# A change to a kernel

A Trainium2 kernel in raw Bass. Each change is traced through the code before it is run; then its result is given, and at the end why.

## The inputs

From the reference program:

~~~python
D_MODEL = 1024
BATCH = 1
SEQ = 1024
DEPTH = 2
DEC_BATCH = 1
DEC_SEQ = 64
PAST_LEN = 256
CHUNK = 64
Q_BLOCK = 128
N_EVEN = (DEPTH + 1) // 2
N_ODD = DEPTH // 2
HEAD_DIM = 64
H_A = 4
DK_A = HEAD_DIM
DV_A = 2 * HEAD_DIM
H_B = 8
DK_B = HEAD_DIM
H_C = D_MODEL // HEAD_DIM
C_PAST_CHUNKS = 8
C_BAND_PAST = C_PAST_CHUNKS * CHUNK
REL_CLIP = 256
D_FF = 4 * D_MODEL
NORM_EPS = 1e-6
A_QK = H_A * 2 * DK_A
A_V = H_A * DV_A
B_QK = H_B * DK_B
D_IN_EVEN = 2 * A_QK + A_V + 3 * B_QK + H_B
D_MIX = A_V + B_QK
NEG_INF = -1e30
kernel_name = 'hybrid_streaming_encoder_step'
_drawn_inputs = setup_inputs
def setup_inputs(seed: int = 0) -> dict:
    key = jax.random.key(seed)
    ks = jax.random.split(key, 32)
    def nrm(k, shape, scale=1.0):
        return scale * jax.random.normal(k, shape, jnp.float32)
    w_c = min(C_BAND_PAST, PAST_LEN)
    return {
        'x_prompt': nrm(ks[0], (BATCH, SEQ, D_MODEL)),
        'x_sample': nrm(ks[1], (DEC_BATCH, DEC_SEQ, D_MODEL)),
        'cache_a_k': nrm(ks[2], (N_EVEN, DEC_BATCH, PAST_LEN, H_A, 2 * DK_A)),
        'cache_a_v': nrm(ks[3], (N_EVEN, DEC_BATCH, PAST_LEN, H_A, DV_A)),
        'cache_b_k': nrm(ks[4], (N_EVEN, DEC_BATCH, PAST_LEN, H_B, DK_B)),
        'cache_b_v': nrm(ks[5], (N_EVEN, DEC_BATCH, PAST_LEN, H_B, DK_B)),
        'cache_b_logf': jax.nn.log_sigmoid(2.0 + nrm(ks[6], (N_EVEN, DEC_BATCH, PAST_LEN, H_B), 0.5)),
        'cache_c_k': nrm(ks[7], (N_ODD, DEC_BATCH, w_c, H_C, HEAD_DIM)),
        'cache_c_v': nrm(ks[8], (N_ODD, DEC_BATCH, w_c, H_C, HEAD_DIM)),
        'w_in_even': nrm(ks[9], (N_EVEN, D_MODEL, D_IN_EVEN), D_MODEL ** -0.5),
        'b_forget': 2.0 + nrm(ks[10], (N_EVEN, H_B), 0.1),
        'lam_q1': nrm(ks[11], (N_EVEN, DK_A), 0.1),
        'lam_k1': nrm(ks[12], (N_EVEN, DK_A), 0.1),
        'lam_q2': nrm(ks[13], (N_EVEN, DK_A), 0.1),
        'lam_k2': nrm(ks[14], (N_EVEN, DK_A), 0.1),
        'subln_g': 1.0 + nrm(ks[15], (N_EVEN, DV_A), 0.05),
        'w_out_even': nrm(ks[16], (N_EVEN, D_MIX, D_MODEL), D_MIX ** -0.5),
        'w_in_odd': nrm(ks[17], (N_ODD, D_MODEL, 3 * D_MODEL), D_MODEL ** -0.5),
        'rel_bias': nrm(ks[18], (N_ODD, H_C, 2 * REL_CLIP + 1), 0.5),
        'w_out_odd': nrm(ks[19], (N_ODD, D_MODEL, D_MODEL), D_MODEL ** -0.5),
        'g_pre_mix': 1.0 + nrm(ks[20], (DEPTH, D_MODEL), 0.05),
        'g_post_mix': 1.0 + nrm(ks[21], (DEPTH, D_MODEL), 0.05),
        'g_pre_ffn': 1.0 + nrm(ks[22], (DEPTH, D_MODEL), 0.05),
        'g_post_ffn': 1.0 + nrm(ks[23], (DEPTH, D_MODEL), 0.05),
        'w_ffn_up': nrm(ks[24], (DEPTH, D_MODEL, D_FF), D_MODEL ** -0.5),
        'w_ffn_down': nrm(ks[25], (DEPTH, D_FF, D_MODEL), D_FF ** -0.5),
    }
def setup_inputs(seed=0):
    import zlib
    import numpy as np
    out = dict(_drawn_inputs(seed))
    spreads = {}
    factors = {}
    for name, (base, spread) in spreads.items():
        noise = np.random.default_rng([zlib.crc32(name.encode()), seed]).standard_normal(out[name].shape)
        drawn = base * np.exp(spread * noise) if base else spread * noise
        out[name] = __import__('jax').numpy.asarray(drawn.astype(out[name].dtype))
    for name, factor in factors.items():
        out[name] = (out[name] * factor).astype(out[name].dtype)
    return out
~~~

## The kernel

This version passes the check below. Parts that the changes do not touch are left out, as marked.

~~~python
import concourse.bass as bass
from concourse import mybir
from contextlib import ExitStack, contextmanager
P = 128
D_MODEL, D_FF = 1024, 4096
KT_D = D_MODEL // P
N_PROMPT, N_SAMPLE, N_CACHE = 1024, 64, 256
TOK = N_PROMPT + N_SAMPLE
CHUNKS = [(0, 384), (384, 384), (768, 320)]
GROUPS = 8
FF_GROUPS = 8
KCOLS = N_PROMPT + N_CACHE + N_SAMPLE
# ... lines 13 to 36 left out
NEG = -1e30
# ... lines 38 to 54 left out
    def __init__(self, kind, layer, reps, per, units=0, att="", g0=0, proj=False, f=0, last=False, nxt=0):
        self.kind, self.layer, self.reps, self.per = kind, layer, reps, per
        self.units = units
        self.att, self.g0, self.proj = att, g0, proj
        self.f, self.last, self.nxt = f, last, nxt
        self.base, self.unit, self.loaded = {}, 0, 0
# ... lines 61 to 63 left out
        return sum(len(slot) for slot in self.slots[:max(s, 0)])
# ... lines 65 to 71 left out
        return max(k1 for k1 in self.blocks(self.spot(k)[0]) if k1 == k or self.tile(k1) // 4 == self.tile(k) // 4)
# ... lines 73 to 93 left out
FROM_ONE = ("S", "ttr", "T", "tA", "tD", "pv", "oe", "oa", "ot", "ost")
def make_sections():
# ... lines 96 to 112 left out
    for layer in (0, 1):
# ... lines 114 to 125 left out
        for f, reps in ((0, 1), (1, FF_GROUPS - 2), (FF_GROUPS - 1, 1)):
            last = f == FF_GROUPS - 1
            nxt = 4 if not last else 3 if layer == 0 else 0
            per = add(dict(D=36, evD=36, uhi=12, um=12, uu=12, whi=4 + nxt, wlo=4 + nxt), quad, stage_loads(range(nxt)))
            out.append(Section("FF", layer, reps, per, units=8, f=f, last=last, nxt=nxt))
    base, unit, loaded = add(dict(whi=4, wlo=4), quad, {name: 1 for name in FROM_ONE}), 0, 4
    for s in out:
        s.base, s.unit, s.loaded = dict(base), unit, loaded
# ... lines 134 to 139 left out
def section(kind, layer, last=False):
    return next(s for s in SECTIONS if s.kind == kind and s.layer == layer and (not last or s.last))
NORMS = {0: dict(pre=("pre_mix", 0)), 1: dict(post=("post_mix", 0), pre=("pre_ffn", 0)),
         2: dict(post=("post_ffn", 0), pre=("pre_mix", 1)), 3: dict(post=("post_mix", 1), pre=("pre_ffn", 1)),
         4: dict(post=("post_ffn", 1))}
JOBS = [(n, c, part) for n in range(5)
        for c, part in (((0, "post"), (0, "pre"), (1, "post"), (2, "post"), (1, "pre"), (2, "pre")) if n % 2 else
                        ((0, "post"), (1, "post"), (0, "pre"), (2, "post"), (1, "pre"), (2, "pre"))) if part in NORMS[n]]
GAINS = [(which, layer) for which in ("pre_mix", "post_mix", "pre_ffn", "post_ffn") for layer in (0, 1)]
def nth_of(n, c, part):
    return [j for j in JOBS if j[2] == part].index((n, c, part))
AFTER_OUT = {
    "act": dict(post_rq=(-7.3, 1.3, 5.5), pre_hi0=(-5.75, 2.75, 7.4), pre_sq0=(-5.25, 3.25, 7.9), pre_hi1=(-4.8, 3.7, 8.4),
# ... lines 153 to 159 stand in the diff
    "act": dict(post_rq=(1.05, 6.05, 11), pre_hi0=(2.5, 7.1, 12.5), pre_sq0=(2.9, 7.2, 12.9), pre_hi1=(3.5, 7.9, 13.5),
# ... lines 161 to 173 stand in the diff
def norm_pieces(engine, n, start, end):
    plan = AT_END if n == 4 else AFTER_OUT if n % 2 else AFTER_FF
    at = [(t, c, what) for what, ticks in plan[engine].items() for c, t in enumerate(ticks)]
    return [(c, what) for t, c, what in sorted(at) if start <= t < end]
SQUARES = {1: 2 * KT_D, 2: 3 * KT_D, 3: 2 * KT_D, 4: 3 * KT_D}
def squares_at(n, t=0):
    return sum(SQUARES[k] for k in range(1, n)) + t
# ... lines 181 to 187 left out
def build_program(nc, x_in, w_in, gains_in, subg_in, bf_in, lam_in, kcache, vcache, logf_cache, alibi, rel_bias,
# ... lines 189 to 192 left out
    with ctx:
# ... lines 194 to 202 left out
        XH, XL = own("XH", [P, 8 * TOK], f32r), own("XL", [P, 8 * TOK], f32r)
# ... lines 204 to 206 left out
        ident, mean = own("ident", [P, P]), own("mean", [P, P])
# ... lines 208 to 215 left out
        stats = own("stats", [P, 14])
# ... lines 217 to 220 left out
        XRES, _ = place("XRES", r, [P, 8 * TOK])
        U, _ = place("U", r, [P, 8 * TOK], f32r)
        ACC, z = place("ACC", r + xb, [P, 8 * TOK])
# ... lines 224 to 227 left out
        TS, _ = place("TS", z2, [P, 2, 384])
# ... lines 229 to 245 left out
        ZF, _ = place("ZF", f0, [8, KCOLS])
        FA, _ = place("FA", f0 + KCOLS * 4, [8, KCOLS])
        LF, f1 = place("LF", f0 + 4 * N_PROMPT * 4, [8, KCOLS])
# ... lines 249 to 253 left out
        NC, _ = place("NC", f0 - KCOLS * 4, [8, KCOLS])
# ... lines 255 to 261 left out
        ps = ctx.enter_context(nc.psum_tensor("ps", [P, 8, 512], f32))
        def semaphore(name):
            return ctx.enter_context(nc.semaphore("s_" + name))
        names = ("D evA evD "
# ... lines 266 to 269 left out
                 "ms rs on2 ot oa "
                 "ost os0 os1 os2 os3 ohi olo o7h o7l "
                 "uhi um uu").split()
# ... lines 273 to 279 stand in the diff
            if not isinstance(value, int) or value > 0:
                eng.wait_ge(sem[name], value)
        @contextmanager
# ... lines 283 to 288 left out
        def ct(buf, c, k, n=1):
            o, w = CHUNKS[c]
            return buf[:, 8 * o + k * w:8 * o + (k + n) * w]
        def gain(which, k):
            j = KT_D * GAINS.index(which) + k
            return G[:, j:j + 1]
# ... lines 295 to 298 left out
            eng.wait_ge(sem["rf"], JOBS.index((n, 2, "pre")) + 1)
# ... lines 300 to 327 left out
            sp.dma_start(G[:, :], gains_in).then_inc(sem["gain"], 16)
# ... lines 329 to 332 left out
            sp.dma_start(ct(XRES, 0, 4, 4), x_in[:, h:2 * h]).then_inc(sem["xi0"], 16)
# ... lines 334 to 351 left out
                        sp.wait_ge(sem["ps"], 3)
# ... lines 353 to 430 left out
                sp.wait_ge(sem["ya"], k // 2 + 1)
                sp.dma_start(y_out[:, 8 * o + k * w:8 * o + (k + 2) * w], ct(ACC, 2, k, 2)).then_inc(sem["yst"], 16)
            sp.wait_ge(sem["yst"], 64)
# ... lines 434 to 447 left out
            def norm(n, c, what):
                o, w = CHUNKS[c]
                cols = slice(8 * o, 8 * (o + w))
                if what == "post_load" and n in (2, 4):
                    pool.wait_ge(sem["D"], section("FF", n // 2 - 1, True).at(None, "D", 12 + (8 * (c + 1) if n == 2 else 0)))
                    pool.wait_ge(sem[f"xst{c}"], 16 * (n - 1))
                    dst = ct(XRES, c, 0, 8) if n == 2 else ct(XH, c, 0, 8).bitcast(f32)
                    pool.dma_start(dst, x_scr[n - 2][:, cols]).then_inc(sem[f"xl{c}"], 16)
                elif what == "post_a1":
                    pool.wait_ge(sem["xs"], 2 * nth_of(n, c, "post") + 2)
                    pool.wait_ge(sem[f"xl{c}"], 16 * n)
                    pool.tensor_tensor(ct(ACC, c, 4, 4), ct(XH, c, 4, 4).bitcast(f32), ct(ACC, c, 4, 4), ALU.subtract).then_inc(sem["xu"], 1)
                elif what == "post_store":
                    pool.wait_ge(sem["xu"], 2 * nth_of(n, c, "post") + 2)
                    if n == 4:
                        pool.dma_start(y_out[:, cols], ct(ACC, c, 0, 8)).then_inc(sem[f"xst{c}"], 16)
                    else:
                        pool.dma_start(x_scr[n - 1][:, cols], ct(XRES, c, 0, 8)).then_inc(sem[f"xst{c}"], 16)
# ... lines 466 to 471 left out
                pool.wait_ge(sem["sqo"], squares_at(n, t + 1))
                if first:
                    pool.tensor_copy(PSO[:, o:o + w], SQ[:, t % 2, 0:w]).then_inc(sem["sum"], 1)
                else:
                    pool.wait_ge(sem["sum"], squares_at(n, t))
                    pool.tensor_tensor(PSO[:, o:o + w], PSO[:, o:o + w], SQ[:, t % 2, 0:w], ALU.add).then_inc(sem["sum"], 1)
# ... lines 478 to 481 left out
            pool.wait_ge(sem["ps"], 3)
# ... lines 483 to 493 left out
                            pool.wait_ge(sem["flogf"], 2)
# ... lines 495 to 531 left out
                            pool.wait_ge(sem["S"], sec.at(None, "S"))
# ... lines 533 to 562 left out
        def _(act):
# ... lines 564 to 568 left out
            def norm(n, c, what):
                w = CHUNKS[c][1]
                h = int(what[-1]) if what[-1].isdigit() else 0
                if what.endswith("rq"):
                    j, cols = JOBS.index((n, c, what[:-3])), slice(CHUNKS[c][0], CHUNKS[c][0] + w)
                    act.wait_ge(sem["sta"], j + 1)
                    act.activation(RB[:, cols], ps[:, 6 + j % 2, 0:w], ACT.Abs_reciprocal_sqrt, bias=eps[:, 0:1], scale=2.0).then_inc(sem["zr"], 1)
                    act.wait_ge(sem["zr"], j + 1)
                    wait(act, "rf", j - 1)
                    act.activation(ZZH[:, j % 2, 0:w], RB[:, cols], ACT.Square).then_inc(sem["zs"], 1)
                    return
                if n == 0:
                    act.wait_ge(sem["gain"], 16)
                    act.wait_ge(sem["x0h" if (c, h) == (0, 0) else f"xi{c}"], 16)
                else:
                    act.wait_ge(sem["xu"], 2 * nth_of(n, c, "post") + h + 1)
                if what[:-1] == "pre_sq":
                    act.activation(ct(ACC, c, 4 * h, 4), ct(XRES, c, 4 * h, 4), ACT.Square).then_inc(sem["sqx"], 1)
                else:
                    for k in range(4 * h, 4 * h + 4):
                        ins = act.activation(ct(XH, c, k), ct(XRES, c, k), ACT.Copy, scale=gain(NORMS[n]["pre"], k))
                    ins.then_inc(sem["hh"], 1)
# ... lines 591 to 593 left out
            def square(n, t, src):
                wait(act, "sum", squares_at(n, t - 1))
# ... lines 596 to 600 left out
            act.activation(stats[:, 13:14], mean[:, 0:1], ACT.Copy)
            act.wait_ge(sem["gain"], 16)
            act.wait_ge(sem["x0q"], 16)
            for k in range(2):
                ins = act.activation(ct(XH, 0, k), ct(XRES, 0, k), ACT.Copy, scale=gain(("pre_mix", 0), k))
            ins.then_inc(sem["hq"], 1)
            act.wait_ge(sem["ld0"], 16)
            act.copy(WH[0][:, 0:4 * P], WS[0][:, 0:4 * P]).then_inc(sem["wha"], 1)
            act.wait_ge(sem["x0h"], 16)
            for k in range(2, 4):
# ... lines 611 to 617 stand in the diff
            norm(0, 0, "pre_sq1")
            hi_unit(first, None, 3, 3, 2, 0)
            norm(0, 1, "pre_hi0")
            norm(0, 1, "pre_hi1")
            norm(0, 1, "pre_sq0")
            norm(0, 1, "pre_sq1")
            norm(0, 0, "pre_rq")
            norm(0, 2, "pre_hi0")
            norm(0, 2, "pre_hi1")
            norm(0, 2, "pre_sq0")
            norm(0, 2, "pre_sq1")
            norm(0, 1, "pre_rq")
            act.wait_ge(sem["rbias"], 16)
            act.activation(RB1[:, 383:767], RB0[:, 129:513][:, ::-1], ACT.Copy, scale=-1.0).then_inc(sem["rel"], 1)
            act.activation(RB1[:, 767:768], RB0[:, 128:129], ACT.Copy, scale=-1.0).then_inc(sem["rel"], 1)
            act.activation(RB1[:, 0:383], RB0[:, 512:513].to_broadcast([16, 383]), ACT.Copy, scale=-1.0).then_inc(sem["rel"], 1)
            norm(0, 2, "pre_rq")
            act.wait_ge(sem["const"], 80)
            for sec in SECTIONS:
                if sec.kind == "T0":
                    if sec.layer == 0:
                        hi_unit(sec, None, 0, 0, 1, sec.at(None, "D", 9))
                        act.wait_ge(sem["lamdot"], 2)
                        act.activation(LP[:, :], LP[:, :], ACT.Exp).then_inc(sem["lamexp"], 1)
                        act.wait_ge(sem["fabs"], 1)
                        act.activation(FA[:, 0:TOK], FA[:, 0:TOK], ACT.Exp, scale=-1.0).then_inc(sem["fexp"], 1)
# ... lines 644 to 654 stand in the diff
                        norms_over(act, sec)
                        act.wait_ge(sem["lam"], 1)
                        act.wait_ge(sem["evD"], sec.base["evD"] - 2)
                        act.copy(Qh[:, 0:TOK], QT[:, :]).then_inc(sem["qkhi"], 1)
                        act.wait_ge(sem["evD"], sec.base["evD"] - 1)
                        act.wait_ge(sem["kc"], sec.base["kc"])
                        before = SECTIONS[SECTIONS.index(sec) - 1]
# ... lines 662 to 665 left out
                    with runs(act, sec) as i:
# ... lines 667 to 673 left out
                        def empty_turned(k):
# ... lines 675 to 678 left out
                            for dst, src in turned(kind, sec.order[k], sec.tile(k), 0):
                                ins = act.copy(dst, src)
# ... lines 681 to 692 left out
                        def last_output_hi(c):
                            t0, w = CHUNKS[c]
# ... lines 695 to 740 left out
                                    act.wait_ge(sem["S"], sec.at(i, "S", 18))
# ... lines 742 to 776 left out
                        square(1 + 2 * sec.layer, t, ps[:, (t + 2) % 6, 0:w]).then_inc(sem["sqo"], 1)
# ... lines 778 to 785 left out
                else:
                    with runs(act, sec) as i:
# ... lines 788 to 798 left out
                        def gains(t):
                            for v in (2 * t, 2 * t + 1):
                                act.wait_ge(sem["sqo"], squares_at(2 + 2 * sec.layer, v + 1))
                                acc = ct(ACC, t // 4, v % 8)
# ... lines 803 to 810 left out
                                square(2 + 2 * sec.layer, v, ct(ACC, c, v % 8)).then_inc(sem["sqo"], 1)
# ... lines 812 to 823 left out
        def _(dve):
            def factor(j, c, k):
                w = CHUNKS[c][1]
                return ps[:, 6 + j % 2:7 + j % 2, 0:w].to_broadcast([P, k, w])
            def norm(n, c, what):
                part, step = what.split("_")
# ... lines 830 to 832 left out
                if step == "red0":
                    dve.wait_ge(sem["sqx"], 2 * nth_of(n, c, "pre") + 2)
                    dve.tensor_tensor(ct(ACC, c, 0, 4), ct(ACC, c, 0, 4), ct(ACC, c, 4, 4), ALU.add).then_inc(sem["tr"], 1)
                elif step == "red1":
                    k = nth_of(n, c, "pre")
                    dve.wait_ge(sem["tr"], 2 * k + 1)
                    dve.tensor_tensor(ct(ACC, c, 0, 2), ct(ACC, c, 0, 2), ct(ACC, c, 2, 2), ALU.add).then_inc(sem["tr"], 1)
                    if k:
                        dve.wait_ge(sem["sta"], [m for m, job in enumerate(JOBS) if job[2] == "pre"][k - 1] + 1)
                    dve.wait_ge(sem["tr"], 2 * k + 2)
                    dve.tensor_tensor(PSX[:, 0:w], ct(ACC, c, 0), ct(ACC, c, 1), ALU.add).then_inc(sem["ps"], 1)
                elif step == "st":
                    dve.wait_ge(sem["zs"], j + 1)
                    bank = ps[:, 6 + j % 2, 0:w]
                    dve.scalar_tensor_tensor(out=bank, in0=bank, scalar=0.5 * EPS, in1=ZZH[:, j % 2, 0:w],
                                             op0=ALU.add, op1=ALU.mult).then_inc(sem["nu"], 1)
# ... lines 849 to 866 stand in the diff
                    dve.wait_ge(sem["gn"], 24 + 8 * c + 4 * h + 4)
                    acc = ct(ACC, c, 4 * h, 4).rearrange("p (k w) -> p k w", k=4)
                    dve.tensor_tensor(acc, acc, factor(j, c, 4), ALU.mult).then_inc(sem["xs"], 1)
                elif n == 4 and step in ("a0", "a1"):
                    h, k0 = int(step[1]), nth_of(n, c, "post")
                    dve.wait_ge(sem["xs"], 2 * k0 + h + 1)
                    dve.wait_ge(sem[f"xl{c}"], 16 * n)
                    dve.tensor_tensor(ct(ACC, c, 4 * h, 4), ct(XH, c, 4 * h, 4).bitcast(f32), ct(ACC, c, 4 * h, 4), ALU.subtract).then_inc(sem["xu"], 1)
                elif step in ("x0", "x1"):
                    h, k0 = int(step[1]), nth_of(n, c, "post")
                    dve.wait_ge(sem["rf"], j + 1)
                    if n % 2:
                        dve.wait_ge(sem["evA"], section("OUT", n // 2).at(None, "evA", (0, 12, 16)[c]))
                    else:
                        dve.wait_ge(sem["gn"], 24 * (n // 2 - 1) + 8 * c + 4 * h + 4)
                    if n % 2 and c == 0:
                        for k in range(4 * h, 4 * h + 4):
                            ins = dve.scalar_tensor_tensor(out=ct(ACC, c, k), in0=oc0(k), scalar=gain(NORMS[n]["post"], k),
                                                           in1=ps[:, 6 + j % 2, 0:w], op0=ALU.mult, op1=ALU.mult)
                    else:
                        acc = ct(ACC, c, 4 * h, 4).rearrange("p (k w) -> p k w", k=4)
                        ins = dve.tensor_tensor(acc, acc, factor(j, c, 4), ALU.mult)
                    ins.then_inc(sem["xs"], 1)
                    dve.wait_ge(sem["xs"], 2 * k0 + h + 1)
                    dve.wait_ge(sem[f"xl{c}"], 16 * n)
                    dve.tensor_tensor(ct(XRES, c, 4 * h, 4), ct(XRES, c, 4 * h, 4), ct(ACC, c, 4 * h, 4), ALU.subtract).then_inc(sem["xu"], 1)
                elif step in ("lo", "lo0", "lo1"):
                    for h in range(2) if step == "lo" else (int(step[2]),):
                        dve.wait_ge(sem["hh"], 2 * nth_of(n, c, "pre") + h + 1)
                        for k in range(4 * h, 4 * h + 4):
                            ins = dve.scalar_tensor_tensor(out=ct(XL, c, k), in0=ct(XRES, c, k), scalar=gain(NORMS[n]["pre"], k),
                                                           in1=ct(XH, c, k).bitcast(f32), op0=ALU.mult, op1=ALU.subtract)
                        ins.then_inc(sem["hl"], 1)
            def norm_at(n, tick):
                for c, what in norm_pieces("dve", n, tick, tick + 1):
                    norm(n, c, what)
            def last_squares(n):
                o, w = CHUNKS[2]
                dve.wait_ge(sem["sqo"], squares_at(n, 24))
                dve.tensor_tensor(PSX[:, 0:w], SQ[:, 0, 0:w], SQ[:, 1, 0:w], ALU.add).then_inc(sem["fin"], 1)
                dve.wait_ge(sem["fin"], n // 2)
                dve.wait_ge(sem["sum"], squares_at(n, 22))
                dve.tensor_tensor(PSO[:, o:o + w], PSO[:, o:o + w], PSX[:, 0:w], ALU.add).then_inc(sem["sum"], 2)
            def scaled(n, c):
                dve.wait_ge(sem["rf"], JOBS.index((n, c, "pre")) + 1)
            def empty_qkv(c, u, bank):
                t0, w = CHUNKS[c]
                if u == 0:
                    dve.scalar_tensor_tensor(out=QT[:, t0:t0 + w], in0=bank[:, 0:w], scalar=0.125, in1=RB[:, t0:t0 + w],
                                             op0=ALU.mult, op1=ALU.mult).then_inc(sem["evD"], 1)
                elif u == 1 and c < 2:
                    dve.scalar_tensor_tensor(out=KT[:, t0:t0 + w], in0=bank[:, 0:w], scalar=-1.0, in1=RB[:, t0:t0 + w],
                                             op0=ALU.mult, op1=ALU.mult).then_inc(sem["evD"], 1)
                elif u == 1:
                    dve.scalar_tensor_tensor(out=KT[:, t0:N_PROMPT], in0=bank[:, 0:N_PROMPT - t0], scalar=-1.0, in1=RB[:, t0:N_PROMPT],
# ... lines 922 to 929 left out
            dve.wait_ge(sem["gain"], 16)
            def low_weights(n, u):
                dve.wait_ge(sem["whi"], n + 1)
                wait(dve, "wlo", n)
                dve.tensor_tensor(WL[u][:, :], WS[STAGE[u]][:, :], WH[u][:, :].bitcast(f32), ALU.subtract).then_inc(sem["wlo"], 1)
            def statistics(c, what):
                for step in what.split():
                    norm(0, c, "pre_" + step)
            def low_first(k0):
                dve.wait_ge(sem["hh" if k0 else "hq"], 1)
                for k in range(k0, k0 + 2):
                    ins = dve.scalar_tensor_tensor(out=ct(XL, 0, k), in0=ct(XRES, 0, k), scalar=gain(("pre_mix", 0), k),
                                                   in1=ct(XH, 0, k).bitcast(f32), op0=ALU.mult, op1=ALU.subtract)
                ins.then_inc(sem["hl" if k0 else "lq"], 1)
                half = slice(2 * k0 * P, 2 * k0 * P + 4 * P)
                dve.wait_ge(sem["whi" if k0 else "wha"], 1)
                dve.tensor_tensor(WL[0][:, half], WS[0][:, half], WH[0][:, half].bitcast(f32), ALU.subtract)\
# ... lines 947 to 953 stand in the diff
            low_weights(3, 3)
            statistics(1, "lo0 lo1 red0 red1")
            statistics(0, "st")
            statistics(2, "lo")
            dve.wait_ge(sem["const"], 80)
            dve.tensor_scalar(subg[:, :], subg[:, :], 1.0 - LAM_INIT, None, ALU.mult).then_inc(sem["lam"], 1)
            for sec in SECTIONS:
                if sec.kind == "T0" and sec.layer == 0:
                    def empty_start(s):
                        c = s // 4
                        t0, w = CHUNKS[c]
# ... lines 965 to 981 left out
                    for k in range(2):
                        dve.tensor_tensor_reduce(out=LQ[:, 2 * k, :], in0=LQ[:, 2 * k, :], in1=LQ[:, 2 * k + 1, :],
                                                 scale=1.0, scalar=0.0, op0=ALU.mult, op1=ALU.add,
# ... lines 985 to 987 left out
                    dve.tensor_scalar(ZF[:, 0:TOK], ZF[:, 0:TOK], bF[:, 0:1], None, ALU.add).then_inc(sem["fz"], 1)
                    dve.wait_ge(sem["fz"], 1)
                    dve.scalar_tensor_tensor(out=FA[:, 0:TOK], in0=ZF[:, 0:TOK], scalar=-1.0, in1=ZF[:, 0:TOK],
                                             op0=ALU.mult, op1=ALU.max).then_inc(sem["fabs"], 1)
                    low_weights(sec.loaded, 0)
                    empty_start(9)
                    dve.wait_ge(sem["lamexp"], 1)
                    dve.tensor_tensor(nlam[:, :], LP[:, 1:2], LP[:, 0:1], ALU.subtract).then_inc(sem["lam"], 1)
# ... lines 996 to 1005 stand in the diff
                            dve.wait_ge(sem["D"], sec.at(None, "D", s + 1))
                            scaled(2, s // 3)
                            empty_qkv(s // 3, s % 3, ps[:, s % 6, :])
                    def pieces(c, what):
# ... lines 1010 to 1016 stand in the diff
                    pieces(2, "post_x0")
                    empty_next(1)
                    pieces(2, "post_x1 pre_lo0 pre_lo1")
                    pieces(1, "pre_red0 pre_red1")
                    empty_next(2)
# ... lines 1022 to 1030 stand in the diff
                        dve.wait_ge(sem["flogf"], 2)
                        dve.wait_ge(sem["zz"], 1)
                        dve.tensor_tensor_scan(NC[:, t0:t1], ZZ[:, t0:t1], LF[:, t0:t1], 0.0, ALU.add, ALU.add).then_inc(sem["fscan"], 1)
                    def low_queries(n):
                        dve.wait_ge(sem["qkhi"], n)
                        dve.tensor_tensor(Ql[:, 0:TOK], QT[:, :], Qh[:, 0:TOK].bitcast(f32), ALU.subtract).then_inc(sem["qklo"], 1)
                    def low_keys(n):
                        dve.wait_ge(sem["qkhi"], n)
                        dve.tensor_tensor(Kl[:, :], KT[:, :], Kh[:, :].bitcast(f32), ALU.subtract).then_inc(sem["qklo"], 1)
                    if sec.g0 % GROUPS == 0:
# ... lines 1041 to 1043 left out
                        low_queries(sec.base.get("qkhi", 0) + 1)
                        low_keys(sec.base.get("qkhi", 0) + 2)
                        dve.wait_ge(sem["D"], sec.base["D"])
# ... lines 1047 to 1055 stand in the diff
                        def scores(k, m):
                            _, _, n, b0 = block_of(kind, sec.order[k])
                            s, o = sec.spot(k)[0], P * sec.tile(k)
                            q, bank, at = sec.score(k, m), 2 + 2 * m + o // 512, o % 512
                            dve.wait_ge(sem["ttr"], sec.at(i, "ttr", 2 * k + m))
                            dve.wait_ge(sem["S"], sec.at(i, "S", 2 * sec.bank_until(k) + m + 1))
                            dve.memset(hold[:, :], 0.0)
                            nb = banks_of(n)
                            dve.tensor_tensor_reduce(
                                out=PR[:, s % 2, m, o:o + n].rearrange("p (b w) -> p b w", b=nb), in0=ps[:, bank:bank + nb, at:at + n // nb],
                                in1=BIAS[:, 0 if kind == "A" else m, b0:b0 + n].rearrange("p (b w) -> p b w", b=nb), scale=1.0, scalar=3.0e38,
                                op0=ALU.add, op1=ALU.min, accum_out=NM[:, q:q + 1]).then_inc(sem["ttr"], 1)
                        def empty_turned(k):
# ... lines 1069 to 1071 left out
                            for dst, src in turned(kind, sec.order[k], sec.tile(k), 1):
                                ins = dve.tensor_copy(dst, src)
# ... lines 1074 to 1140 left out
                        for s in range(len(sec.slots) + 2):
# ... lines 1142 to 1169 left out
                            if not sec.proj and s in (4, 8, 10):
                                c = (s - 3) // 3
                                t0, w = CHUNKS[c]
                                dve.wait_ge(sem["o7h"], sec.at(i, "o7h", c + 1))
                                dve.tensor_tensor(ct(XL, c, 7), OT[:, t0:t0 + w], ct(XH, c, 7).bitcast(f32), ALU.subtract)\
# ... lines 1175 to 1183 left out
                            if sec.proj and s == len(sec.slots):
                                low_unit(1)
                                if kind != "A":
# ... lines 1187 to 1192 stand in the diff
                        wait(dve, "red", 3 * sec.layer + (0, 2, 1, 0, 0)[k])
                        out = ct(ACC, 0, 0, k) if k > 1 else PSO[:, 0:CHUNKS[0][1]]
                        dve.tensor_tensor(out, ct(ACC, 0, 0, k), ct(ACC, 0, k, k), ALU.add).then_inc(sem["red"], 1)
                    for t in range(16):
                        norm_at(1 + 2 * sec.layer, t - OUT_TICK)
                        if t >= 12:
                            low_weights(sec.loaded + t - 8, t - 12)
                elif sec.kind == "FF":
                    with runs(dve, sec) as i:
                        for t in range(12):
# ... lines 1203 to 1213 left out
                            dve.tensor_tensor(TS[:, t % 2, 0:w], TU[:, t % 2, 0:w], TU[:, t % 2, 0:w], ALU.mult).then_inc(sem["um"], 1)
                            dve.wait_ge(sem["um"], sec.at(i, "um", t + 1))
                            dve.wait_ge(sem["uhi"], sec.at(i, "uhi", t + 1))
                            dve.tensor_tensor(ct(U, c, 4 + u), TS[:, t % 2, 0:w], ct(U, c, u).bitcast(f32), ALU.subtract)\
# ... lines 1218 to 1220 left out
                        for t in range(12):
                            c, u = t // 4, t % 4
                            w = CHUNKS[c][1]
                            for v in (2 * t, 2 * t + 1):
                                dve.wait_ge(sem["D"], sec.at(i, "D", 12 + v + 1))
                                acc = ct(ACC, c, 2 * u + v % 2)
                                if sec.f == 0:
                                    dve.tensor_copy(acc, ps[:, v % 6, 0:w]).then_inc(sem["evD"], 1)
# ... lines 1229 to 1238 stand in the diff
                        for tick in range(NORM_ON, LAST_TICK + 1):
                            norm_at(4, tick)
        @block.tensor
        def _(pe):
            def norm(n, c, what):
                part, step = what.split("_")
                w, j = CHUNKS[c][1], JOBS.index((n, c, part))
                if step == "stat":
                    if part == "post":
                        src = PSO[:, CHUNKS[c][0]:CHUNKS[c][0] + w]
                        if n % 2 and c == 0:
                            pe.wait_ge(sem["red"], 3 * (n // 2 + 1))
                        else:
                            pe.wait_ge(sem["sum"], squares_at(n, (0, 12, 16)[c] if n % 2 else 8 * (c + 1)))
                    else:
                        src = PSX[:, 0:w]
                        pe.wait_ge(sem["ps"], nth_of(n, c, "pre") + 1)
                    if j >= 2 and JOBS[j - 2][2] == "post":
                        pe.wait_ge(sem["xs"], 2 * nth_of(*JOBS[j - 2]) + 2)
                    else:
                        wait(pe, "rf", j - 1)
                    pe.matmul(ps[:, 6 + j % 2, 0:w], mean[:, :], src, start=True, stop=True).then_inc(sem["sta"], 1)
# ... lines 1261 to 1268 left out
            def step(bank, c, slot, n=None, tick=None):
                for m in range(N_MM):
                    if n is not None and m % 6 == 0:
                        norm_until(n, tick - 1 + m / N_MM)
                    ins = product(bank, CHUNKS[c][1], c, slot, 0, m, XH, KT_D, (XL, 0))
# ... lines 1274 to 1278 left out
                pe.wait_ge(sem["hl"], 2 * nth_of(n, c, "pre") + 2)
# ... lines 1280 to 1282 left out
            for sec in SECTIONS:
                if sec.kind == "T0":
                    if sec.layer == 0:
                        at = {(2, 12): 0, (6, 0): 1, (8, 0): 2}
                        for s in range(12):
# ... lines 1288 to 1290 left out
                            elif s >= 6:
# ... lines 1292 to 1294 left out
                            for m in range(N_MM):
                                if (s, m) in at:
                                    norm(0, at[s, m], "pre_stat")
                                if (s, m) == (0, 0):
                                    pe.wait_ge(sem["lq"], 1)
                                    pe.wait_ge(sem["wla"], 1)
                                elif (s, m) == (0, 6):
# ... lines 1302 to 1307 stand in the diff
                                if (s, m) == (11, 0):
                                    pe.wait_ge(sem["rf"], 3)
                                ins = product(ps[:, s % 6 if s < 11 else 7, :], CHUNKS[c][1], c, u, 0, m, XH, KT_D, (XL, 0))
                            ins.then_inc(sem["D"], 1)
                    for s in range(9 if sec.layer == 1 else 0):
# ... lines 1313 to 1318 left out
                        if s == 8:
                            norm_until(2, NORM_ON + 8, 0.25)
                            pe.wait_ge(sem["rf"], JOBS.index((2, 1, "pre")) + 1)
# ... lines 1322 to 1324 left out
                elif sec.kind == "ATT":
                    kind = sec.att
                    if sec.g0 % GROUPS == 0:
                        pe.wait_ge(sem["rf"], JOBS.index((2 * sec.layer, 2, "pre")) + 1)
                    with runs(pe, sec) as i:
                        def emptied(k):
                            wait(pe, "tA", sec.at(i, "tA", k))
                            wait(pe, "tD", sec.at(i, "tD", min(k, sec.per["tD"])))
# ... lines 1333 to 1364 left out
                                        ins.then_inc(sem["S"], 1)
# ... lines 1366 to 1388 left out
                        def outputs(k):
# ... lines 1390 to 1397 left out
                            for n, (o, v, t) in enumerate(tiles):
                                ends = dict(start=n == 0, stop=n == len(tiles) - 1)
                                if kind == "A":
                                    ins = pe.matmul(ps[:, 6, c:c + P], PT[0:v, 0, a + o // P, :], V[0:v, t, :], **ends)
                                    continue
                                for m in range(2):
                                    f = slice(64 * m, 64 * m + 64)
                                    ins = pe.matmul(ps[f, 6, c:c + P], V[0:v, t, f], PT[0:v, m, a + o // P, :], **ends)
# ... lines 1406 to 1413 left out
                        for s in range(len(sec.slots) + 2):
                            p0, turn_at, p1 = slot_products(sec.pace, s)
                            for p in range(p0, p1 + 1):
# ... lines 1417 to 1438 left out
                                        if c == 0:
                                            weights(sec, i, u)
                                else:
# ... lines 1442 to 1448 stand in the diff
                                        weights(sec, i, t)
                                    if t == 0 and m % 3 == 0:
                                        o = m // 3
                                        name = "olo" if o < 7 else "o7l"
                                        pe.wait_ge(sem[name], sec.at(i, name, o + 1 if o < 7 else 1))
                                ins = product(ps[:, bank, :], CHUNKS[c][1], c, u, 0, m, XH, KT_D, (XL, 0))
                                if m == N_MM - 1:
                                    ins.then_inc(sem["D"], 1)
# ... lines 1457 to 1459 left out
                elif sec.kind == "OUT":
# ... lines 1461 to 1583 left out
~~~

## The check

Each version is built for the chip and then run in the instruction-level simulator with its race detector on. The run must end, and the outputs must be finite and agree with the reference within bounds. A version can fail by a data race, a semaphore race, a deadlock, NaN or inf, wrong values, a read of memory that it has not written, or a refusal by the build. The simulator fills memory that was never written with NaN and refuses most reads of bytes that still belong to an earlier tile.

## Change 1, to the kernel above

~~~diff
--- before.py
+++ after.py
@@ -153,7 +153,7 @@
                 pre_sq1=(-4.3, 4.2, 8.9), pre_rq=(-0.3, 8.3, 12.1)),
     "dve": dict(post_st=(-6.9, 1.5, 6.0), post_x0=(-6.75, 2.0, 6.4), post_x1=(-5.75, 2.75, 7.4), pre_lo0=(-4.75, 3.75, 8.4),
                 pre_lo1=(-4.1, 4.95, 8.5), pre_red0=(-4.2, 6.05, 9.2), pre_red1=(-4.15, 6.1, 9.25), pre_st=(-0.05, 8.7, 12.6)),
-    "pe": dict(post_stat=(-7.75, 0.75, 5.5), pre_stat=(-0.5, 8.25, 12)),
+    "pe": dict(post_stat=(-7.75, 0.75, 5.5), pre_stat=(-0.5, 8.25, 12.5)),
     "pool": dict(post_store=(-4.9, 3.6, 8)),
 }
 AFTER_FF = {
@@ -161,13 +161,13 @@
                 pre_sq1=(3.9, 8.5, 13.9), pre_rq=(8.3, 14.9, 15.7)),
     "dve": dict(post_st=(2.05, 6.6), post_x0=(2.5, 6.9), post_x1=(3.5, 7.9), pre_lo0=(4.5,), pre_lo1=(4.6,),
                 pre_red0=(6.2,), pre_red1=(6.25,), pre_st=(8.8,)),
-    "pe": dict(post_stat=(0.75, 6, 10.75), pre_stat=(7.75, 14.4, 15.3)),
+    "pe": dict(post_stat=(0.75, 6.4, 10.75), pre_stat=(8, 14.4, 15.3)),
     "pool": dict(post_load=(0, 4, 8), post_store=(3.95, 8.5, 14)),
 }
 AT_END = {
-    "act": dict(post_rq=(1.2, 6.05, 9.2)),
-    "dve": dict(post_st=(1.7, 6.6, 9.05), post_m0=(1.75, 6.9, 9.75), post_a0=(1.8, 8.1, 9.8), post_m1=(2.75, 9.1, 10.75), post_a1=(2.8, 99, 10.8)),
-    "pe": dict(post_stat=(0.75, 5.75, 8.75)),
+    "act": dict(post_rq=(1.2, 5.05, 9.2)),
+    "dve": dict(post_st=(1.7, 6.6, 9.05), post_m0=(1.75, 6.9, 9.75), post_a0=(1.8, 7.1), post_m1=(2.75, 8.1, 9.8), post_a1=(2.8,)),
+    "pe": dict(post_stat=(0.75, 5.5, 8.75)),
     "pool": dict(post_load=(-2.9, -2.8, -2.7), post_store=(3.6, 9.5), post_a1=(99, 9.3)),
 }
 LAST_TICK = 13
@@ -273,7 +273,7 @@
         sem = {n: semaphore(n) for n in names}
         sem.update({n: semaphore(n) for n in (
             "x0q hq lq wha wla fin x0h xi0 xi1 xi2 evG zz sq0 red xl0 xl1 xl2 xst0 xst1 xst2 "
-            "sqo sum sqx tr ps sta zr zs nu rf gn ym ya yst xs xu hh hl").split()})
+            "sqo sum sqx tr ps sta zr zs nu rf gn ym ya yst xs xu hh hl hm lm").split()})
         sem.update({n: semaphore(n) for n in "gain const pad ones fz fabs fexp flog fl flogf fscan fst fnc lamdot lamexp lam rbias rel rels toep vb".split()})
         block = ctx.enter_context(nc.Block())
         def wait(eng, name, value):
@@ -611,7 +611,12 @@
                 ins = act.activation(ct(XH, 0, k), ct(XRES, 0, k), ACT.Copy, scale=gain(("pre_mix", 0), k))
             ins.then_inc(sem["hh"], 1)
             act.copy(WH[0][:, 4 * P:], WS[0][:, 4 * P:]).then_inc(sem["whi"], 1)
-            norm(0, 0, "pre_hi1")
+            act.wait_ge(sem["xi0"], 16)
+            for k in range(4, 8):
+                ins = act.activation(ct(XH, 0, k), ct(XRES, 0, k), ACT.Copy, scale=gain(("pre_mix", 0), k))
+                if k == 5:
+                    ins.then_inc(sem["hm"], 1)
+            ins.then_inc(sem["hh"], 1)
             hi_unit(first, None, 1, 1, 1, 0)
             hi_unit(first, None, 2, 2, 1, 0)
             norm(0, 0, "pre_sq0")
@@ -644,11 +649,11 @@
                         act.wait_ge(sem["fexp"], 1)
                         act.activation(FA[:, 0:TOK], FA[:, 0:TOK], ACT.Ln, bias=1.0).then_inc(sem["flog"], 1)
                     for s in range(9 if sec.layer == 1 else 0):
-                        if s == 6:
-                            act.activation(stats[:, 13:14], mean[:, 0:1], ACT.Exp)
                         if s in (6, 7):
                             hi_unit(sec, None, s - 6, s - 6, 1, sec.at(None, "D", s + 1))
                         norm_at(2, NORM_ON + s)
+                        if s == 6:
+                            act.activation(stats[:, 13:14], mean[:, 0:1], ACT.Exp)
                 elif sec.kind == "ATT":
                     kind = sec.att
                     if sec.g0 % GROUPS == 0:
@@ -849,18 +854,17 @@
                     dve.wait_ge(sem["nu"], j + 1)
                     dve.scalar_tensor_tensor(out=bank if part == "post" else RB[:, cols], in0=bank, scalar=-1.5, in1=RB[:, cols],
                                              op0=ALU.add, op1=ALU.mult).then_inc(sem["rf"], 1)
-                elif (n, c) == (4, 2) and step in ("m0", "a0", "m1", "a1"):
-                    if step == "m0":
-                        dve.wait_ge(sem["rf"], j + 1)
-                        dve.wait_ge(sem["gn"], 48)
-                        dve.wait_ge(sem["xl2"], 16 * n)
-                    k = 4 * int(step[1])
-                    if step[0] == "m":
-                        for k1 in (k, k + 2):
-                            acc = ct(ACC, c, k1, 2).rearrange("p (k w) -> p k w", k=2)
-                            dve.tensor_tensor(acc, acc, factor(j, c, 2), ALU.mult).then_inc(sem["ym"], 1)
-                            dve.wait_ge(sem["ym"], k1 // 2 + 1)
-                            dve.tensor_tensor(ct(ACC, c, k1, 2), ct(XH, c, k1, 2).bitcast(f32), ct(ACC, c, k1, 2), ALU.subtract).then_inc(sem["ya"], 1)
+                elif (n, c) == (4, 2) and step == "m0":
+                    dve.wait_ge(sem["rf"], j + 1)
+                    dve.wait_ge(sem["gn"], 48)
+                    for k in range(0, 8, 2):
+                        acc = ct(ACC, c, k, 2).rearrange("p (k w) -> p k w", k=2)
+                        dve.tensor_tensor(acc, acc, factor(j, c, 2), ALU.mult).then_inc(sem["ym"], 1)
+                elif (n, c) == (4, 2) and step == "m1":
+                    dve.wait_ge(sem["xl2"], 16 * n)
+                    for k in range(0, 8, 2):
+                        dve.wait_ge(sem["ym"], k // 2 + 1)
+                        dve.tensor_tensor(ct(ACC, c, k, 2), ct(XH, c, k, 2).bitcast(f32), ct(ACC, c, k, 2), ALU.subtract).then_inc(sem["ya"], 1)
                 elif n == 4 and step in ("m0", "m1"):
                     h = int(step[1])
                     dve.wait_ge(sem["rf"], j + 1)
@@ -947,7 +951,16 @@
                     .then_inc(sem["wlo" if k0 else "wla"], 1)
             low_first(0)
             low_first(2)
-            statistics(0, "lo1")
+            for k in range(4, 8):
+                if k == 4:
+                    dve.wait_ge(sem["hm"], 1)
+                elif k == 6:
+                    dve.wait_ge(sem["hh"], 2)
+                ins = dve.scalar_tensor_tensor(out=ct(XL, 0, k), in0=ct(XRES, 0, k), scalar=gain(("pre_mix", 0), k),
+                                               in1=ct(XH, 0, k).bitcast(f32), op0=ALU.mult, op1=ALU.subtract)
+                if k == 5:
+                    ins.then_inc(sem["lm"], 1)
+            ins.then_inc(sem["hl"], 1)
             low_weights(1, 1)
             low_weights(2, 2)
             statistics(0, "red0 red1")
@@ -996,10 +1009,6 @@
                     dve.wait_ge(sem["lam"], 2)
                     dve.tensor_scalar(nlam[:, :], nlam[:, :], -LAM_INIT, None, ALU.add).then_inc(sem["lam"], 1)
                     empty_start(10)
-                    dve.wait_ge(sem["flog"], 1)
-                    for t0, t1, to in ((0, N_PROMPT, 0), (N_PROMPT, TOK, N_PROMPT + N_CACHE)):
-                        dve.scalar_tensor_tensor(out=LF[:, to:to + t1 - t0], in0=ZF[:, t0:t1], scalar=0.0, in1=FA[:, t0:t1],
-                                                 op0=ALU.min, op1=ALU.subtract).then_inc(sem["flogf"], 1)
                 elif sec.kind == "T0":
                     def empty_next(*steps):
                         for s in steps:
@@ -1010,7 +1019,6 @@
                         for step in what.split():
                             norm(2, c, step)
                     pieces(1, "pre_lo0")
-                    last_squares(2)
                     pieces(1, "pre_lo1")
                     pieces(2, "post_st")
                     empty_next(0)
@@ -1022,9 +1030,9 @@
                     pieces(2, "pre_red0")
                     pieces(1, "pre_st")
                     pieces(2, "pre_red1")
-                    empty_next(3)
+                    empty_next(3, 4, 5)
                     pieces(2, "pre_st")
-                    empty_next(4, 5, 6, 7)
+                    empty_next(6, 7)
                 elif sec.kind == "ATT":
                     kind = sec.att
                     def scan(t0, t1):
@@ -1047,9 +1055,11 @@
                         empty_qkv(2, 2, ps[:, 7, :])
                         if sec.layer:
                             low_weights(sec.loaded - 3, 0)
-                        low_weights(sec.loaded - 2, 1)
-                        low_weights(sec.loaded - 1, 2)
                         if sec.layer == 0:
+                            dve.wait_ge(sem["flog"], 1)
+                            for t0, t1, to in ((0, N_PROMPT, 0), (N_PROMPT, TOK, N_PROMPT + N_CACHE)):
+                                dve.scalar_tensor_tensor(out=LF[:, to:to + t1 - t0], in0=ZF[:, t0:t1], scalar=0.0, in1=FA[:, t0:t1],
+                                                         op0=ALU.min, op1=ALU.subtract).then_inc(sem["flogf"], 1)
                             scan(N_PROMPT, KCOLS)
                             dve.wait_ge(sem["rels"], 16)
                     with runs(dve, sec) as i:
@@ -1187,6 +1197,8 @@
                                     low_keys(sec.at(i, "qkhi", 4))
                             for t in ended:
                                 empty_dense(t)
+                            if sec.g0 % GROUPS == 0 and s < 2:
+                                low_weights(sec.loaded - 2 + s, 1 + s)
                 elif sec.kind == "OUT":
                     dve.wait_ge(sem["sq0"], 2 * (sec.layer + 1))
                     for k in (4, 2, 1):
@@ -1229,10 +1241,12 @@
                                 else:
                                     dve.wait_ge(sem["evD"], sec.at(i, "evD", v + 1 - 24))
                                     dve.tensor_tensor(acc, ps[:, v % 6, 0:w], acc, ALU.add).then_inc(sem["evD"], 1)
-                            if sec.last and (sec.layer, t) == (1, 11):
-                                last_squares(4)
-                            if sec.last and 9 <= t and t - 9 < sec.nxt:
+                            if sec.last and t == 11:
+                                last_squares(2 + 2 * sec.layer)
+                            if sec.last and 9 <= t and t - 9 < sec.nxt and (sec.layer, t) != (0, 11):
                                 low_weights(sec.loaded + 4 + t - 9, t - 9)
+                            if sec.last and (sec.layer, t) == (0, 10):
+                                low_weights(sec.loaded + 6, 2)
                             if sec.last:
                                 norm_at(2 + 2 * sec.layer, t - 3)
                     if sec.last and sec.layer == 1:
@@ -1302,6 +1316,8 @@
                                     pe.wait_ge(sem["hl"], 1)
                                 elif (s, m) == (0, 12):
                                     weights(sec, None, u)
+                                    pe.wait_ge(sem["lm"], 1)
+                                elif (s, m) == (0, 18):
                                     pe.wait_ge(sem["hl"], 2)
                                 elif u == 0 and m % 12 == 0:
                                     pe.wait_ge(sem["hl"], 2 * c + 1 + m // 12)
@@ -1442,7 +1458,7 @@
                                     c, u, bank = 0, t % 4, (0, 1, 7)[t % 3]
                                     if m == 0 and t < 3:
                                         pe.wait_ge(sem["evD"], sec.at(i, "evD"))
-                                        emptied(1)
+                                        emptied(1 if t else 0)
                                     elif m == 0:
                                         pe.wait_ge(sem["evA"], sec.at(i, "evA", t - 2))
                                     if m == 0:
~~~

### Trace

1. Hunks in diff order.
 - Tick tables: `pre_stat` AFTER_OUT c2 12 to 12.5. AFTER_FF `post_stat` c1 6 to 6.4, `pre_stat` c0 7.75 to 8. AT_END moves ACT `post_rq` c1, PE `post_stat` c1 and DVE m/a steps. These touch banks 6/7.
 - New semaphores `hm`, `lm`.
 - ACT start: `pre_hi1` opened out, `hm` after k=5.
 - ACT T0 layer 1: the Exp into `stats[:, 13:14]` moves after `norm_at`.
 - DVE (4,2): m0 multiplies all, m1 subtracts all; `ym`, `ya`.
 - DVE start: `lo1` opened out, `lm` after k=5.
 - DVE: LF writes (`flogf`) move from T0 to the first ATT section.
 - DVE T0: `last_squares(2)` removed, `empty_next` regrouped.
 - DVE ATT: two `low_weights` move into slots 0 and 1.
 - DVE FF: `last_squares` at t=11 for both layers; `low_weights` index 2 moves to t=10.
 - PE T0: `lm` at m=12, `hl` 2 at m=18.
 - PE ATT: `emptied(1 if t else 0)`.

2. Start-up split. Does every XH/XL byte have a writer before its read? ACT waits `xi0` 16, the semaphore that `norm` chose for (c,h)=(0,1); `gain` was awaited earlier. k=4,5 then `hm`; k=6,7 then `hh`, total 2 as before. DVE waits `hm` 1 at k=4 and `hh` 2 at k=6. ScalarE's queue is strict FIFO, so the increment on k=5 also covers k=4. PE: `lq` guards m 0–5, `hl` 1 guards 6–11, `lm` 12–17, `hl` 2 from 18. The passing guards sat at 0, 6 and 12 for k pairs 0–1, 2–3 and 4–7, so six products per pair fits. It closes at `elif (s, m) == (0, 18)`.

3. (4,2) steps. Are the counts whole? m0 increments `ym` to 4; m1 waits `ym` k//2+1 = 1..4 and raises `ya` 1..4. SP waits `sem["ya"], k // 2 + 1`. m1 (9.8) sorts after m0 (9.75), and m1 still waits `xl2` 64 before reading XH. The a0/a1 entries for c2 are gone from the table, so the generic `n == 4` branch never gets c=2. For c1, a0 at 7.1 follows m0 at 6.9, and Pool's `post_a1` waits both `xs` halves. Closed.

4. AT_END c1: ACT `post_rq` 5.05 waits for a PE stat at 5.5. Can it stall PE? The stat needs `sum` at 16 squares, from v≤15. PE's next down products need banks emptied by DVE's `evD`, and DVE waits on ACT's result only at `post_st` 6.6. No cycle appears in printed lines. The AFTER_FF 6.4 move has the same shape.

5. T0 regrouping: `empty_next(3, 4, 5)` needs `scaled(2, 1)`, fed by `pieces(1, "pre_st")` just before; 6 and 7 need chunk 2, after `pre_st` c2. PE s=6 and s=7 reuse banks 0 and 1, emptied by steps 0 and 1. Closed.

6. `last_squares(2)` now runs at t=11 of the last FF section of layer 0. It writes PSX: `dve.tensor_tensor(PSX[:, 0:w], SQ[:, 0, 0:w], SQ[:, 1, 0:w], ALU.add)`, w=320. Who else holds PSX then? In n=2, `pre_red1` of c0 is at 6.25, so `norm_at(2, t - 3)` runs it at t=9 and PSX holds chunk 0's sums of squares. The reader is PE's `pre_stat`, `src = PSX[:, 0:w]`, w=384, now at tick 8. DVE's proof that the read is over is `pre_st` at 8.8, through `zs` and `sta`. `norm_at` for tick 8 stands after `last_squares` in the same trip. Formerly `last_squares(2)` ran in T0, after all tick-8 pieces, and was ordered.

7. Where does PE stand at tick 8? DVE's FF ticks end at 8, then `range(NORM_ON, ...)` continues, so NORM_ON looks like 9. PE's `step` uses `norm_until(n, tick - 1 + m / N_MM)`, one tick behind; T0 s=0 with tick 9 would begin at 8.0. Cross-check: AT_END `post_stat` c2 at 8.75 waits for 24 squares, which need the last FF product, so PE's FF products must end at or before 8.75. Likewise c0 at 0.75 needs v=7 finished. End tick 8 fits both. `norm_pieces` uses `start <= t < end`, so an entry at exactly 8 is not taken by an end of 8.0. It falls at m=6 of T0's first step, after the last FF product. The old 7.75 fell at m=0 of that same step.

8. Does any wait in `last_squares(2)` cover that matmul? DVE has waited `D` for v=23; by step 7 that increment precedes the stat on PE. `sqo` at 24 squares comes from ACT, `sum` at 22 from Pool, `fin` from DVE itself. None is raised by the stat. `pre_red1` guards every later PSX write with a `sta` wait on the previous pre job; `last_squares` has none.
 The remaining path is ACT: `pre_rq` c0 at 8.3 waits `sta`, so if ACT issued it before square 23, `sqo` would carry the order. That FF loop is left out. A tick-8 piece placed after trip 11's squares, as DVE's `norm_at` stands, gives no order. SBUF has no interlock between engines; the Trainium skill's overview calls unsynchronised concurrent access a real hazard. On that layout DVE may overwrite columns 0–319 while PE has yet to read them.

9. `low_weights(sec.loaded + 6, 2)` at t=10: it waits `whi`, before `norm_at` runs `post_x1` c1 (7.9). ACT's `pre_hi1` c1 at 7.9 waits that `xu`. If ACT rounded unit 2 after that piece, the two would block. ACT's `hi_unit` placement is left out; open.

10. LF move: the scan still follows the writes on DVE and waits `flogf` 2. Pool also waits `flogf` 2; whether it must then issue something DVE needs earlier is left out. The weights in slots 0 and 1 keep n = loaded-2 and loaded-1 in order. `emptied(0)` for bank 0 rests on the bank choice in `turn_values`, left out. The Exp move writes only a scratch column.

11. Weighing. Start-up, final chunk and T0 regrouping close. The strongest exposure is PSX: its overwrite moved ahead of the printed wait of `pre_st` that proves chunk 0's statistics matmul has read it, while that matmul moved later. The doubt is ACT's unseen order. A stall at t=10 ranks second. Forecast: the race detector should report DVE's PSX write against PE's read.

Verdict before the run: it fails with a data race (chance of passing: 36 in 100).

### Result

The version failed with a data race.

~~~text
RaceCondition: Single-core race (core 0)
WRITE(PSX_82) without proper synchronization with prior op READ(PSX_82) which is PE instruction #8806, but this WRITE is only synchronized with PE instructions through #8799.
Prior Instruction I-12705 :  PE Matmult wait:S[s_xs]>=8 out=[dt.float32@ps_set+3584:[[4096, 128], [1, 384]]] in=[dt.float32@PSX_82_set:[[384, 128], [1, 384]], dt.float32@mean_63_set:[[128, 128], [1, 128]]] start_tensor_calc=True stop_tensor_calc=True tile_size=(128, 128) tile_position=(0, 0)  update:S[s_sta]++1
Current Instruction I-5849 : DVE TensorTensor wait:S[s_sqo]>=40 out=[dt.float32@PSX_82_set:[[384, 128], [1, 320]]] in=[dt.float32@SQ_80_set:[[768, 128], [1, 320]], dt.float32@SQ_80_set+384:[[768, 128], [1, 320]]] op=AluOpType.add  update:S[s_fin]++1
~~~

## Trying a fix

Steps 6 to 8 found it. The read, #8806, is chunk 0's `pre_stat` (`s_xs` 8, 384 columns); the DVE write, at `s_sqo` 40, is `last_squares(2)` and covers PE only to #8799. It needs `sta` 12, since that stat is job 11 counted from 0.

~~~diff
--- before.py
+++ after.py
@@ -907,4 +907,6 @@
             def last_squares(n):
                 o, w = CHUNKS[2]
+                if n == 2:
+                    dve.wait_ge(sem["sta"], JOBS.index((n, 0, "pre")) + 1)
                 dve.wait_ge(sem["sqo"], squares_at(n, 24))
                 dve.tensor_tensor(PSX[:, 0:w], SQ[:, 0, 0:w], SQ[:, 1, 0:w], ALU.add).then_inc(sem["fin"], 1)
~~~

The wait counts the very matmul that read `PSX`. DVE has by then issued what that matmul needs: `xs` 8, `ps`, the `XL` tiles and the emptied banks, so no printed cycle appears. Only chunk 2's later statistics need the delayed `sum`. The left-out PE and ACT lines could still hide a stall, and layer 1's end, with its moved AT_END steps, has likely not run yet. A pass is the likelier result. Chance of passing: 77 in 100.

The patched version passed the check.

The patched version passed, not run on a chip. The wait cures the race: it counts the matmul's own increment. `last_squares(2)` stays in the FF trip but cannot overlap that read; moving it below that trip's `norm_at` should also order it, by the printed waits, but was not run. The forecast's "Only chunk 2's later statistics need the delayed `sum`" is false: Pool's later additions and ACT's later squares wait for that total too. No hunk is proven alone.

## Why change 1 failed

A later write to a buffer that another engine reads needs a wait that follows the read's completion. The Trainium skill's overview states it: engines run in parallel and synchronise only through semaphores. Before the change `pre_st` of chunk 0 supplied it, through `zs` and `sta`, ahead of `last_squares(2)` in T0. On a chip the hazard is real: an early overwrite would corrupt chunk 0's statistics; how often is not known.

The trace in hindsight. Steps 6 to 8 decided it and hold: the writer moved ahead of `pre_st` c0, the reader moved later, and no wait in `last_squares` covers the read.

Step 7 inferred NORM_ON and the PE tick from neighbouring entries, with those lines left out. The message's gap of seven instructions fits its m=6, likely. Step 8 left open whether ACT's `pre_rq` c0 preceded the last square; the message settles that no such order reached DVE.

Step 9's possible block at t=10 does not happen: the patched version keeps `low_weights(sec.loaded + 6, 2)` there and ends. Its pass likewise settles for the simulator step 10's doubts over `flogf` and `emptied(0)`.

To carry over. When a write to a shared scratch buffer moves earlier on one engine, list that buffer's last reader on every other engine and find the wait, already passed at the new place, that proves the read complete. Check too whether the same change moved the reader later.
